# Query and key tiles transposed by 32×32 VectorE blocks and a DRAM round trip instead of TensorE, with SP weight loads interleaved into the step order

A Trainium2 kernel in raw Bass, reviewed for correctness before it was run.

## The reference

~~~python
import math
import jax, jax.numpy as jnp
from jax import lax
import numpy as np
D_MODEL = 1024
BATCH = 1
SEQ = 1024
DEPTH = 1
PLE_DIM = 256
D_RNN = 1280
RNN_BLOCKS = 10
RNN_BLOCK_W = D_RNN // RNN_BLOCKS
CONV_W = 4
LRU_C = 8.0
HEAD_DIM = 128
HEADS_PER_GROUP = 4
ATTN_PATTERNS = ((128, 1), (512, 4), (2048, 16))
N_GROUPS = len(ATTN_PATTERNS)
ATT_W = HEADS_PER_GROUP * HEAD_DIM
QKV_W = N_GROUPS * 3 * ATT_W
N_BRANCH = 2
N_IN = 2 * D_RNN + QKV_W + ATT_W + N_BRANCH * D_MODEL
ROPE_THETA = 10000.0
EPS = 1e-6
OFF_Z_RNN = D_RNN
OFF_QKV = 2 * D_RNN
OFF_Z_ATT = OFF_QKV + QKV_W
OFF_GATES = OFF_Z_ATT + ATT_W
kernel_name = "hybrid_rglru_dilated_attn_block"
def rms_norm(x, gain):
    xf = x.astype(jnp.float32)
    var = jnp.mean(xf * xf, axis=-1, keepdims=True)
    return (xf * lax.rsqrt(var + EPS) * gain.astype(jnp.float32)).astype(x.dtype)
def rope(t, cos, sin):
    t1, t2 = jnp.split(t.astype(jnp.float32), 2, axis=-1)
    c = cos[None, :, None, None, :]
    s = sin[None, :, None, None, :]
    return jnp.concatenate([t1 * c - t2 * s, t2 * c + t1 * s], axis=-1).astype(t.dtype)
def causal_depthwise_conv(x, w, b):
    s = x.shape[1]
    xp = jnp.pad(x, ((0, 0), (CONV_W - 1, 0), (0, 0)))
    y = b[None, None, :]
    for k in range(CONV_W):
        y = y + w[k][None, None, :] * xp[:, k:k + s]
    return y
def rg_lru(x, w_a, b_a, w_x, b_x, lam):
    b, s, _ = x.shape
    xf = x.astype(jnp.float32)
    xb = xf.reshape(b, s, RNN_BLOCKS, RNN_BLOCK_W)
    r = jax.nn.sigmoid(jnp.einsum('bsni,nij->bsnj', xb, w_a.astype(jnp.float32)).reshape(b, s, D_RNN) + b_a.astype(jnp.float32))
    i = jax.nn.sigmoid(jnp.einsum('bsni,nij->bsnj', xb, w_x.astype(jnp.float32)).reshape(b, s, D_RNN) + b_x.astype(jnp.float32))
    log_a = -LRU_C * r * jax.nn.softplus(-lam.astype(jnp.float32))[None, None, :]
    a = jnp.exp(log_a)
    mult = jnp.sqrt(-jnp.expm1(2.0 * log_a))
    mult = mult.at[:, 0].set(1.0)
    u = mult * (i * xf)
    def combine(left, right):
        a_l, u_l = left
        a_r, u_r = right
        return a_l * a_r, a_r * u_l + u_r
    _, h = lax.associative_scan(combine, (a, u), axis=1)
    return h.astype(x.dtype)
def dilated_window_attention(q, k, v, window, dilation):
    b, s, h, hd = q.shape
    blk = window // dilation
    sub_len = s // dilation
    n_blk = -(-sub_len // blk)
    padded = n_blk * blk
    def sub(t):
        return t.reshape(b, sub_len, dilation, h, hd)
    qb = jnp.pad(sub(q), ((0, 0), (0, padded - sub_len), (0, 0), (0, 0), (0, 0)))
    qb = qb.reshape(b, n_blk, blk, dilation, h, hd)
    def key_blocks(t):
        tp = jnp.pad(sub(t), ((0, 0), (blk, padded - sub_len), (0, 0), (0, 0), (0, 0)))
        prev = tp[:, :padded].reshape(b, n_blk, blk, dilation, h, hd)
        cur = tp[:, blk:].reshape(b, n_blk, blk, dilation, h, hd)
        return jnp.concatenate([prev, cur], axis=2)
    kb = key_blocks(k)
    vb = key_blocks(v)
    scores = jnp.einsum('bnqchd,bnkchd->bnchqk', qb, kb,
                        preferred_element_type=jnp.float32) * (hd ** -0.5)
    qi = jnp.arange(blk)[:, None]
    kj = jnp.arange(2 * blk)[None, :]
    dist = qi + blk - kj
    key_pos = jnp.arange(n_blk)[:, None, None] * blk + kj[None] - blk
    valid = ((dist >= 0) & (dist <= blk))[None] & (key_pos >= 0)
    scores = jnp.where(valid[None, :, None, None], scores, -jnp.inf)
    m = jnp.max(scores, axis=-1, keepdims=True)
    e = jnp.exp(scores - m)
    den = jnp.sum(e, axis=-1)
    o = jnp.einsum('bnchqk,bnkchd->bnqchd', e, vb.astype(jnp.float32))
    o = o / jnp.moveaxis(den, -1, 2)[..., None]
    lse = jnp.moveaxis(m[..., 0] + jnp.log(den), -1, 2)
    o = o.reshape(b, padded, dilation, h, hd)[:, :sub_len].reshape(b, s, h, hd)
    lse = lse.reshape(b, padded, dilation, h)[:, :sub_len].reshape(b, s, h)
    return o, lse
def setup_inputs(seed: int = 0) -> dict:
    key = jax.random.key(seed)
    ks = jax.random.split(key, 24)
    f32 = jnp.float32
    def nrm(k, shape, scale):
        return jax.random.normal(k, shape, f32) * scale
    u = jax.random.uniform(ks[9], (DEPTH, D_RNN), f32, minval=0.9, maxval=0.999)
    return {
        "x": nrm(ks[0], (BATCH, SEQ, D_MODEL), 1.0),
        "p": nrm(ks[1], (DEPTH, BATCH, SEQ, PLE_DIM), 1.0),
        "norm_mix": 1.0 + nrm(ks[2], (DEPTH, D_MODEL), 0.02),
        "w_in": nrm(ks[3], (DEPTH, D_MODEL, N_IN), D_MODEL ** -0.5),
        "b_in": nrm(ks[4], (DEPTH, N_IN), 0.01),
        "conv_w": nrm(ks[5], (DEPTH, CONV_W, D_RNN), CONV_W ** -0.5),
        "conv_b": nrm(ks[6], (DEPTH, D_RNN), 0.01),
        "w_rg_a": nrm(ks[7], (DEPTH, RNN_BLOCKS, RNN_BLOCK_W, RNN_BLOCK_W), RNN_BLOCK_W ** -0.5),
        "b_rg_a": nrm(ks[8], (DEPTH, D_RNN), 0.01),
        "w_rg_x": nrm(ks[10], (DEPTH, RNN_BLOCKS, RNN_BLOCK_W, RNN_BLOCK_W), RNN_BLOCK_W ** -0.5),
        "b_rg_x": nrm(ks[11], (DEPTH, D_RNN), 0.01),
        "lru_lambda": jnp.log(u) - jnp.log1p(-u),
        "q_norm": 1.0 + nrm(ks[12], (DEPTH, N_GROUPS, HEAD_DIM), 0.02),
        "k_norm": 1.0 + nrm(ks[13], (DEPTH, N_GROUPS, HEAD_DIM), 0.02),
        "w_o_rnn": nrm(ks[14], (DEPTH, D_RNN, D_MODEL), D_RNN ** -0.5),
        "w_o_att": nrm(ks[15], (DEPTH, ATT_W, D_MODEL), ATT_W ** -0.5),
        "w_out": nrm(ks[16], (DEPTH, D_MODEL, D_MODEL), D_MODEL ** -0.5),
        "norm_ple": 1.0 + nrm(ks[17], (DEPTH, D_MODEL), 0.02),
        "w_ple_gate": nrm(ks[18], (DEPTH, D_MODEL, D_MODEL), D_MODEL ** -0.5),
        "b_ple_gate": nrm(ks[19], (DEPTH, D_MODEL), 0.01),
        "w_ple": nrm(ks[20], (DEPTH, PLE_DIM, D_MODEL), PLE_DIM ** -0.5),
    }
def reference(x, p, norm_mix, w_in, b_in, conv_w, conv_b, w_rg_a, b_rg_a, w_rg_x, b_rg_x,
              lru_lambda, q_norm, k_norm, w_o_rnn, w_o_att, w_out, norm_ple, w_ple_gate,
              b_ple_gate, w_ple):
    b, s, _ = x.shape
    pos = jnp.arange(s, dtype=jnp.float32)
    inv_freq = ROPE_THETA ** (-jnp.arange(0, HEAD_DIM, 2, dtype=jnp.float32) / HEAD_DIM)
    ang = pos[:, None] * inv_freq[None, :]
    cos, sin = jnp.cos(ang), jnp.sin(ang)
    for layer in range(DEPTH):
        hn = rms_norm(x, norm_mix[layer])
        proj = jnp.einsum('bsd,dn->bsn', hn, w_in[layer]) + b_in[layer]
        x_rnn = proj[..., :OFF_Z_RNN]
        z_rnn = proj[..., OFF_Z_RNN:OFF_QKV]
        qkv = proj[..., OFF_QKV:OFF_Z_ATT]
        z_att = proj[..., OFF_Z_ATT:OFF_GATES]
        gates = jax.nn.sigmoid(proj[..., OFF_GATES:].reshape(b, s, N_BRANCH, D_MODEL))
        xc = causal_depthwise_conv(x_rnn, conv_w[layer], conv_b[layer])
        h_rnn = rg_lru(xc, w_rg_a[layer], b_rg_a[layer], w_rg_x[layer], b_rg_x[layer], lru_lambda[layer])
        y_rnn = h_rnn * jax.nn.silu(z_rnn)
        qkv = qkv.reshape(b, s, N_GROUPS, 3, HEADS_PER_GROUP, HEAD_DIM)
        q = rms_norm(qkv[:, :, :, 0], q_norm[layer][:, None, :])
        k = rms_norm(qkv[:, :, :, 1], k_norm[layer][:, None, :])
        v = qkv[:, :, :, 2]
        q = rope(q, cos, sin)
        k = rope(k, cos, sin)
        outs, lses = [], []
        for g, (window, dilation) in enumerate(ATTN_PATTERNS):
            o_g, lse_g = dilated_window_attention(q[:, :, g], k[:, :, g], v[:, :, g], window, dilation)
            outs.append(o_g)
            lses.append(lse_g)
        wts = jax.nn.softmax(jnp.stack(lses, axis=0), axis=0)
        att = jnp.sum(wts[..., None] * jnp.stack(outs, axis=0), axis=0)
        att = att.astype(x.dtype).reshape(b, s, ATT_W)
        y_att = att * jax.nn.silu(z_att)
        yr = jnp.einsum('bsc,cd->bsd', y_rnn, w_o_rnn[layer])
        ya = jnp.einsum('bsc,cd->bsd', y_att, w_o_att[layer])
        merged = gates[:, :, 0] * yr + gates[:, :, 1] * ya
        x = x + jnp.einsum('bsd,de->bse', merged, w_out[layer])
        pe = jnp.einsum('bsk,kd->bsd', p[layer], w_ple[layer])
        pg = jax.nn.sigmoid(jnp.einsum('bsd,de->bse', rms_norm(x, norm_ple[layer]), w_ple_gate[layer]) + b_ple_gate[layer])
        x = x + pg * pe
    return x
_drawn_inputs = setup_inputs
def setup_inputs(seed=0):
    import zlib
    import numpy as np
    out = dict(_drawn_inputs(seed))
    spreads = {}
    factors = {'norm_mix': 8.0,
     'b_in': 8.0,
     'conv_b': 24.238,
     'b_rg_a': 64.0,
     'b_rg_x': 64.0,
     'q_norm': 8.0,
     'k_norm': 8.0,
     'norm_ple': 64.0,
     'b_ple_gate': 64.0,
     'p': 3.089,
     'w_ple_gate': 4.625,
     'w_ple': 3.092}
    for name, (base, spread) in spreads.items():
        noise = np.random.default_rng([zlib.crc32(name.encode()), seed]).standard_normal(out[name].shape)
        drawn = base * np.exp(spread * noise) if base else spread * noise
        out[name] = __import__('jax').numpy.asarray(drawn.astype(out[name].dtype))
    for name, factor in factors.items():
        out[name] = (out[name] * factor).astype(out[name].dtype)
    return out
~~~

## The kernel before

This version passed the check below.

Parts that the change does not touch are left out, as marked.

~~~python
from contextlib import ExitStack
import numpy as np
import concourse.bass as bass
from concourse import mybir
F32 = mybir.dt.float32
F32R = mybir.dt.float32r
ALU = mybir.AluOpType
ACT = mybir.ActivationFunctionType
P = 128
S = 1024
D = 1024
HALF = 512
NT = S // P
KD = D // P
RNN = 1280
NJ = RNN // P
CONV = 4
LRU_C = 8.0
HEADS = 4
GROUPS = 3
PLE = 256
KP = PLE // P
HD = 128
UNITS = GROUPS * HEADS
CHUNK = 4
CHUNKS = UNITS * 3 // CHUNK
SLOTS_Q = CHUNKS * NT
EPS = 1e-6
SCALE = float(HD) ** -0.5
MASKED = -1.0e30
CLASSES = (1, 4, 8)
OFF_Z_RNN = RNN
OFF_QKV = 2 * RNN
OFF_Z_ATT = OFF_QKV + GROUPS * 3 * HEADS * HD
OFF_GATES = OFF_Z_ATT + HEADS * HD
RNN_BLOCKS = 2 * KD + 2
PIECES_RNN = NJ * RNN_BLOCKS // 4
PIECES_QKV = CHUNKS * KD
PIECES_TAIL = (HEADS * KD + 2 * KD * KD + KD * HEADS + KD * NJ) // 4 + 2 * KD + 2 * (KD + KP)
RAW = 4
RING = 16
RING_Q = 12
FIRST_QKV = PIECES_RNN
FIRST_TAIL = FIRST_QKV + PIECES_QKV
PIECES = FIRST_TAIL + PIECES_TAIL
PIECES_Z = (2 * KD + HEADS) * KD // 4
FIRST_O = FIRST_TAIL + PIECES_Z
def ring_slot(p):
    if p < FIRST_QKV:
        return p % RING
    if p < FIRST_O:
        return (p - FIRST_QKV) % RING_Q
    return (p - FIRST_O) % RING
def slot_before(p):
    return max((o for o in range(p) if ring_slot(o) == ring_slot(p)), default=None)
Z_MAIN = [(kind, t, h) for kind, t in [("gate", t) for t in range(11)]
          + [("z", 0), ("gate", 11), ("z", 1), ("gate", 12), ("z", 2), ("gate", 13), ("z", 3)]
          + [("gate", t) for t in range(14, 16)] for h in range(2)]
TILES = UNITS * NT
FIRST_ORDER = (0, 2, 1, 3)
LAST_FIRST = 3
def rnn_done(n):
    return FIRST_ORDER.index(n) + 1 if n < 4 else n + 1
START = [("norm", t) for t in range(4)] + [("hn", n) for n in range(6)] + [("norm", 4), ("hn", 6), ("hn", 7)] \
    + [("norm", t) for t in range(5, NT)] + [("hn", n) for n in range(KD, 2 * KD)]
LAG_T, LAG_QK, LAG_ET, LAG_PV = 2, 4, 5, 6
STEPS = TILES + LAG_PV
FIRST_STEP, STEP_BLOCKS = 90, 6
STEP_AT = {FIRST_STEP + STEP_BLOCKS * A: A for A in range(STEPS)}
def main_order():
    order = []
    for K in range(1, KD * (SLOTS_Q + len(Z_MAIN)) + 1):
        if K % KD == 0:
            order.append(("slot", K // KD - 1))
        if K in STEP_AT:
            order.append(("step", STEP_AT[K]))
    return order
MAIN_ORDER = main_order()
Q_STAT = 15
P_CUT = (2, 4)
WARM = 16
SOFTPLUS_AT = 12
N_A = 4 * NJ
N_Z = N_A + SLOTS_Q
N_O = N_Z + len(Z_MAIN)
N_W = N_O + 3 * 2 * KD
N_P = N_W + 2 * NT
def o_step(i):
    stage, r = divmod(i, 2 * KD)
    h, d = divmod(r, KD) if stage == 2 else (r % 2, r // 2)
    return stage, d, h
# ... lines 92 to 94 left out
def has_prev(g, tile):
    return prev_tile(g, tile) is not None
def last_reader(g, tile):
    lag = (1, HEADS, NT)[g]
    return tile + lag if tile + lag < NT else tile
# ... lines 100 to 102 left out
PERM_FIRST, PERM_FREE = 19, 23
PERM_BLOCKS = [(h, i) for h in range(2) for i in range(2 * KD)]
PERM_PIECE = {FIRST_QKV + 2 * KD + RING_Q: 0, FIRST_QKV + 3 * KD + RING_Q: 1}
# ... lines 106 to 109 left out
def parts_in(c):
    g, r = divmod(c, 3)
    return [(HEADS * g + (CHUNK * r + b) // 3, (CHUNK * r + b) % 3, b) for b in range(CHUNK)]
def chunk_sources(c):
    g, r = divmod(c, 3)
    u, col = HEADS * g + CHUNK * r // 3, CHUNK * r % 3 * HD
# ... lines 116 to 133 left out
def build_layer(nc, a):
    stack = ExitStack()
    with stack:
        def sem(name):
            return stack.enter_context(nc.semaphore(name))
# ... lines 139 to 141 left out
        H, RW = 0, 69632
        R = RW + RAW * HALF * 4
        E = R + RING_Q * 2 * HALF * 4
        X = R + RING * 2 * HALF * 4
        C = X + 67584
# ... lines 147 to 209 left out
        NA = 5
# ... lines 211 to 226 left out
        bank = [stack.enter_context(nc.psum_tensor(f"bank{i}", [P, HALF], F32)) for i in range(8)]
        def hn_part(w, k, h):
            return hn[:, 1 + 2 * k + w].rearrange("p (q h i) -> p h q i", q=4, h=2)[:, h]
        def perm_part(w, k, h):
            return hn[:, 2 * k + w].rearrange("p (c n i) -> p n c i", c=4, n=2)[:, h]
        def by_tile(t):
            return t.rearrange("p (q i) -> p q i", q=4)
        def start_bank(n):
            return bank[(4, 5, 6, 7, 1, 3)[n % 6]]
        y_dram = nc.dram_tensor("y_dram", (NJ, 2, P, S), F32, kind="Internal").ap()
        o_dram = nc.dram_tensor("o_dram", (UNITS, P, S), F32, kind="Internal").ap()
        gate_dram = nc.dram_tensor("gate_dram", (2 * KD, P, S), F32, kind="Internal").ap()
        stat_dram = nc.dram_tensor("stat_dram", (2, TILES, P), F32, kind="Internal").ap()
        mw_dram = nc.dram_tensor("mw_dram", (GROUPS, HEADS * NT, P), F32, kind="Internal").ap()
        raw_in = [sem(f"raw_in{i}") for i in range(RAW)]
        hi_cut = sem("hi_cut")
        w_ready = sem("w_ready")
        w_used = sem("w_used")
        consts_in = sem("consts_in")
        chan_in = sem("chan_in")
        x_in = [sem(f"x_in{t}") for t in range(NT)]
        vec_step = sem("vec_step")
        act_step = sem("act_step")
        consts_set = sem("consts_set")
        warm_set = sem("warm_set")
# ... lines 252 to 270 left out
        r_done = sem("r_done")
        rg_read = sem("rg_read")
        a2_done = sem("a2_done")
        g_done = sem("g_done")
# ... lines 275 to 277 left out
        y_cut = sem("y_cut")
        y_out = sem("y_out")
        acon_in = sem("acon_in")
        gq_in = sem("gq_in")
        perm_done = sem("perm_done")
        cs_in = [sem("cs_in0"), sem("cs_in1")]
        cs_neg = [sem("cs_neg0"), sem("cs_neg1")]
        bq_in = [sem("bq_in0"), sem("bq_in1")]
        qkv_done = sem("qkv_done")
        sq_done = sem("sq_done")
        std_done = sem("std_done")
        qkr_done = sem("qkr_done")
        tq_done = sem("tq_done")
        qkT_done = sem("qkT_done")
        qk_done = sem("qk_done")
        max_done = sem("max_done")
        exp_done = sem("exp_done")
        et_done = sem("et_done")
        etc_done = sem("etc_done")
        pv_done = sem("pv_done")
        ot_done = sem("ot_done")
        o_out = [sem("o_out0"), sem("o_out1")]
        statT_done = sem("statT_done")
        stat_set = sem("stat_set")
        stat_out = sem("stat_out")
        rows_in = sem("rows_in")
# ... lines 304 to 365 left out
        def _(sp):
            def load(s, src):
                sp.dma_start(raw[:, s], src).then_inc(raw_in[s], 16)
            for t in range(4):
                sp.dma_start(x_nat[:, t], a["x"][t * P:(t + 1) * P, :]).then_inc(x_in[t], 16)
            for dst, src in ((ident, "ident"), (gain_mix, "gain_mix")):
                sp.dma_start(dst[:], a[src]).then_inc(consts_in, 16)
            for s in range(RAW):
                load(s, a["w_rnn_s"][s])
            for t in range(4, NT):
                sp.dma_start(x_nat[:, t], a["x"][t * P:(t + 1) * P, :]).then_inc(x_in[t], 16)
            for dst, src in ((bias_in, "bias_in"), (chan, "chan")):
                sp.dma_start(dst[:], a[src]).then_inc(chan_in, 16)
            sp.dma_start(spare_first[:, :, 0], chunk_bias(0).rearrange("p (q i) -> p q i", q=4)).then_inc(bq_in[0], 16)
            for p in range(RAW, PIECES):
                sp.wait_ge(w_ready, p + 1 - RAW)
                if p < FIRST_QKV:
                    load(p % RAW, a["w_rnn_s"][p])
                elif p < FIRST_TAIL:
                    c, k = divmod(p - FIRST_QKV, KD)
                    for u, col, width, dst in chunk_sources(c):
                        sp.dma_start(raw[:, p % RAW, dst:dst + width], a["w_qkv_s"][u * KD + k, :, col:col + width]
                                     ).then_inc(raw_in[p % RAW], 16)
                else:
                    load(p % RAW, a["w_tail_s"][p - FIRST_TAIL])
        @block.gpsimd
        def _(pool):
            steps = [0]
            def pool_link(ins):
                steps[0] += 1
                ins.then_inc(pool_step, 1)
                pool.wait_ge(pool_step, steps[0])
            def softplus():
                G = nc.gpsimd
                pool.wait_ge(lam_ratio, 1)
                q, z, z2, sr, mx = (sp_t[:, i] for i in (2, 3, 4, 5, 0))
                pool_link(G.tensor_tensor(z2, z, z, ALU.mult))
                pool_link(G.tensor_scalar(sr, z2, 1.0 / 15, 1.0 / 13, ALU.mult, ALU.add))
                for odd in (11, 9, 7, 5, 3, 1):
                    pool_link(G.tensor_tensor(q, sr, z2, ALU.mult))
                    pool_link(G.tensor_scalar(sr, q, 1.0 / odd, None, ALU.add))
                pool_link(G.tensor_tensor(q, sr, z, ALU.mult))
                pool_link(G.tensor_scalar(mx, chan[:, 7], -1.0, 0.0, ALU.mult, ALU.max))
                pool_link(G.tensor_scalar(q, q, 2.0, None, ALU.mult))
                pool_link(G.tensor_tensor(sr, q, mx, ALU.add))
                pool_link(G.tensor_scalar(c_pos[:], sr, LRU_C, None, ALU.mult))
                G.tensor_scalar(c_neg[:], sr, -LRU_C, None, ALU.mult).then_inc(c_done, 1)
            nc.gpsimd.memset(warm[:], 0.0).then_inc(warm_set, 1)
            nc.gpsimd.memset(eps_t[:], EPS).then_inc(consts_set, 1)
            def lo_part(p):
                pool.wait_ge(hi_cut, p + 1)
                nc.gpsimd.tensor_tensor(ring[:, ring_slot(p), 1], raw[:, p % RAW],
                                        ring[:, ring_slot(p), 0].bitcast(F32), ALU.subtract).then_inc(w_ready, 1)
            def hi_part(p):
                nc.gpsimd.tensor_scalar(ring[:, ring_slot(p), 0], raw[:, p % RAW], 1.0, 1.0,
                                        ALU.mult, ALU.mult).then_inc(hi_cut, 1)
            def permute_hn(h):
# ... lines 423 to 426 left out
                    pool.wait_ge(proj_done, N_A + PERM_FREE + 1)
                    pool.wait_ge(sq_done, PERM_FREE)
                for m in range(2 * KD * h, 2 * KD * (h + 1)):
                    i = PERM_BLOCKS[m][1]
                    if i:
                        pool.wait_ge(perm_done, m)
                    dst = hn[:, i].rearrange("p (c n q i) -> p n c q i", c=4, n=2, q=4)[:, h]
                    src = hn[:, 1 + i].bitcast(F32).rearrange("p (q n i c) -> p n c q i", q=4, n=2, c=4)[:, h]
                    nc.gpsimd.tensor_scalar(dst, src, 1.0, 1.0, ALU.mult, ALU.mult).then_inc(perm_done, 1)
            for p in range(PIECES):
                if p in PERM_PIECE:
                    permute_hn(PERM_PIECE[p])
                pool.wait_ge(raw_in[p % RAW], raw_count(p))
                if slot_before(p) is not None:
                    pool.wait_ge(w_used, slot_before(p) + 1)
                if p == FIRST_O:
                    pool.wait_ge(pv_done, TILES)
                if p >= 1:
                    lo_part(p - 1)
                if p == SOFTPLUS_AT:
                    softplus()
                hi_part(p)
            lo_part(PIECES - 1)
        @block.scalar
        def _(act):
            steps = [0]
            def act_link(ins):
                steps[0] += 1
                ins.then_inc(act_step, 1)
                act.wait_ge(act_step, steps[0])
            act.wait_ge(consts_set, 1)
            act_link(nc.scalar.activation(std_x[:, 0:1], eps_t[:], ACT.Sqrt))
            for what, i in START:
                if what == "norm":
                    act.wait_ge(x_in[i], 16)
                    act_link(nc.scalar.activation(x_junk[:], x_nat[:, i], ACT.Square, accum_out=ssq_x[:, i:i + 1]))
# ... lines 463 to 482 left out
            for j in range(NJ + 1):
                if j >= 1:
# ... lines 485 to 487 left out
                    for h in range(2):
                        act.wait_ge(proj_done, rnn_done(4 * i + 2 + h))
                        nc.scalar.activation(sgbuf[:, i % 2, h * HALF:(h + 1) * HALF], bank[2 + h][:], ACT.Sigmoid,
                                             bias=bias_in[:, NJ + i:NJ + i + 1]).then_inc(z_sig, 1)
                if j < NJ:
                    if j >= 2:
# ... lines 494 to 503 left out
                if j >= 1:
# ... lines 505 to 511 left out
                    for h in range(2):
# ... lines 513 to 515 left out
                        nc.scalar.activation(ibuf[:, i % 2, hs], bank[6 + h][:], ACT.Sigmoid,
                                             bias=chan[:, 6, i:i + 1]).then_inc(rg_read, 1)
                    act.wait_ge(r_done, 2 * i + 2)
                    nc.scalar.activation(tbuf[:], rbuf[:], ACT.Tanh, scale=c_pos[:, i:i + 1])
# ... lines 520 to 525 left out
            spill_y(NJ - 1)
            act.wait_ge(y_done, NJ)
            act.dma_start(bias_qkv[:, 1], chunk_bias(1)).then_inc(bq_in[1], 16)
            def load_gains(g, n):
# ... lines 530 to 535 left out
            def load_cossin(g, half):
                ts = slice(half * NT // 2, (half + 1) * NT // 2)
                old = slice(half, NT, 2) if g == 1 else ts
                act.dma_start(cossin[:, ts, 0:2], a["cossin"][g][:, old]).then_inc(cs_in[half], 16)
            def negate_sin(g, half):
                ts = slice(half * NT // 2, (half + 1) * NT // 2)
                act.wait_ge(cs_in[half], 16 * (g + 1))
                nc.scalar.activation(cossin[:, ts, 2], cossin[:, ts, 1], ACT.Copy, scale=-1.0).then_inc(cs_neg[half], 1)
            for half in range(2):
                load_cossin(0, half)
            def squares(T):
                c, s = divmod(T, NT)
                act.wait_ge(qkv_done, T + 1)
# ... lines 549 to 556 left out
                if s == NT - 1:
                    act.wait_ge(sq_done, T + 1)
                    units = units_after(c)
                    if units[-1] >= HEADS:
                        act.wait_ge(qkr_done, (units[-1] - HEADS) * NT + 1)
                    hs = slice(units[0] % HEADS, units[-1] % HEADS + 1)
                    nc.scalar.activation(std_qk[:, hs].rearrange("p u a b -> p (u a b)"),
# ... lines 564 to 568 left out
            def attention(A):
                if A == 0:
                    for half in range(2):
                        negate_sin(0, half)
                for half in range(2):
                    g, r = divmod(A - 1 + (NT // 2) * (1 - half), HEADS * NT)
                    if r == 0 and 1 <= g < GROUPS:
                        act.wait_ge(qkr_done, A - 1)
                        load_cossin(g, half)
                        if g == 2 and half == 0:
                            load_gains(2, 1)
                    if r == 1 and 1 <= g < GROUPS:
                        negate_sin(g, half)
                g = A - LAG_T
                if 0 <= g < TILES:
                    act.wait_ge(tq_done, g + 1)
                    if g >= NT:
                        old = g - NT
                        act.wait_ge(qk_done, old - old % NT + last_reader(old // (HEADS * NT), old % NT) + 1)
                    s = g % NT
                    nc.scalar.activation(qkT[:, :, s * P:(s + 1) * P],
                                         bank[4][:, 0:2 * P].rearrange("p (w q) -> p w q", w=2),
                                         ACT.Copy).then_inc(qkT_done, 1)
                g = A - LAG_QK
                if 0 <= g < TILES:
                    grp, tile = g // (HEADS * NT), g % NT
                    c0 = 0 if has_prev(grp, tile) else P
                    col = stat_column(g)
                    act.wait_ge(max_done, g + 1)
                    nc.scalar.activation(scores[:, g % 2, c0:], scores[:, g % 2, c0:], ACT.Exp, scale=-1.0,
                                         bias=neg_max[:, col:col + 1], accum_out=den[:, col:col + 1]
                                         ).then_inc(exp_done, 1)
                g = A - LAG_ET
                if 0 <= g < TILES:
                    grp, tile = g // (HEADS * NT), g % NT
                    c0 = 0 if has_prev(grp, tile) else P
                    act.wait_ge(et_done, g + 1)
                    if g >= 2:
                        act.wait_ge(pv_done, g - 1)
                    nc.scalar.activation(probsT[:, g % 2, c0:], bank[6][:, c0:2 * P], ACT.Copy).then_inc(etc_done, 1)
                g = A - LAG_PV
                if 0 <= g < TILES:
                    pair, b = divmod(g, 2)
                    act.wait_ge(pv_done, g + 1)
                    if pair >= 2 and b == 0:
                        act.wait_ge(o_out[pair % 2], 16 * (pair // 2))
                    nc.scalar.activation(o_buf[:, pair % 2, b * P:(b + 1) * P], bank[7][:, 0:P],
                                         ACT.Copy).then_inc(ot_done, 1)
                    if b:
                        act.wait_ge(ot_done, g + 1)
# ... lines 619 to 625 left out
            for what, G in MAIN_ORDER:
# ... lines 627 to 655 left out
                if q == Q_STAT + 5:
                    act.wait_ge(mw_out, 16 * (1 + 2 * HEADS))
                    for r in range(2):
                        act.wait_ge(o_out[r], 16 * TILES // 4)
                loads = range(0)
                if q == Q_STAT + 5:
# ... lines 662 to 676 left out
                if kind == "gate":
                    i = 2 * t + h
                    if i == 0:
                        act.wait_ge(qkv_done, SLOTS_Q)
                    if i >= 2:
                        act.wait_ge(gate_out[i % 2], 16 * (i // 2))
# ... lines 683 to 704 left out
            for i in range(3 * n_stage):
# ... lines 706 to 723 left out
                if i < 2 * (NA + 3):
                    k, w = divmod(i, 2)
                    dst, ready = (yra[:, k, w], yra_in) if k < NA else (yrb[:, k - NA, w], yrb_in)
                    act.dma_start(dst.bitcast(F32), y_dram[k, w]).then_inc(ready, 16)
                if i >= 2 * n_stage:
                    _, d, h = o_step(i)
                    act.wait_ge(o_evac, i + 1)
                    act.wait_ge(vec_sum, i - 2 * n_stage + 1)
                    nc.scalar.activation(m_hi[:, d, h * HALF:(h + 1) * HALF], g_in[i % 3][:],
                                         ACT.Copy).then_inc(m_hi_done, 1)
            act.wait_ge(proj_done, N_W)
            act.dma_start(pT[:], a["p_t"].rearrange("(k p) s -> p k s", p=P)).then_inc(p_in, 16)
# ... lines 736 to 738 left out
            for t in range(NT):
# ... lines 740 to 744 left out
                if t in P_CUT:
                    k = P_CUT.index(t)
                    act.wait_ge(p_in, 16)
                    nc.scalar.activation(pT_hi[:, k], pT[:, k], ACT.Copy).then_inc(pT_hi_done, 1)
            act.wait_ge(pT_lo_done, KP)
            act.dma_start(bias_ple[:], a["bias_ple"].to_broadcast([P, D])).then_inc(bple_in, 16)
            def xgT_hi(t):
                act.wait_ge(xgT_done, t + 1)
                for b in range(2):
                    nc.scalar.activation(m_hi[:, 4 * b:4 * b + 4, t * P:(t + 1) * P],
                                         bank[4 + b][:].rearrange("p (k q) -> p k q", k=4),
                                         ACT.Copy).then_inc(xgT_hi_done, 1)
            for t in range(NT):
                act.wait_ge(x2_done, NT + t + 1)
# ... lines 759 to 780 left out
        def _(dve):
            steps = [0]
            def link(ins):
                steps[0] += 1
                ins.then_inc(vec_step, 1)
                dve.wait_ge(vec_step, steps[0])
            V = nc.vector
# ... lines 788 to 803 left out
            link(V.tensor_tensor(tap_bias[:], bias_in[:, 0:NJ], chan[:, CONV - 1], ALU.mult))
            V.tensor_tensor(tap_bias[:], tap_bias[:], chan[:, 4], ALU.add).then_inc(tap_set, 1)
            dve.wait_ge(lam_exp, 1)
            link(V.tensor_scalar(sp_t[:, 2], sp_t[:, 1], 2.0, None, ALU.add))
            link(V.reciprocal(sp_t[:, 4], sp_t[:, 2]))
            V.tensor_tensor(sp_t[:, 3], sp_t[:, 1], sp_t[:, 4], ALU.mult).then_inc(lam_ratio, 1)
            def take_qkv(T):
# ... lines 811 to 814 left out
                if c >= 3:
                    last = max(u for u, x, _ in parts_in(c - 3) if x == 2)
                    dve.wait_ge(pv_done, last * NT + last_reader(c // 3 - 1, s) + 1)
                V.tensor_tensor(qkv[:, c % 3, s], by_tile(bank[(N_A + T) % 4][:]),
                                by_tile(bias_qkv[:, c % 2]) if c else spare_first[:, :, 0],
                                ALU.add).then_inc(qkv_done, 1)
            for j in range(NJ + 1):
                if j >= 1:
                    i = j - 1
                    for h in range(2):
                        dve.wait_ge(z_sig, 2 * i + 1 + h)
                        hs = slice(h * HALF, (h + 1) * HALF)
                        V.scalar_tensor_tensor(sgbuf[:, i % 2, hs], bank[2 + h][:], bias_in[:, NJ + i:NJ + i + 1],
                                               sgbuf[:, i % 2, hs], ALU.add, ALU.mult).then_inc(sz_done, 1)
                if j < NJ:
                    b = j % 2
# ... lines 831 to 848 left out
                if j >= 1:
                    i = j - 1
                    b = i % 2
                    dve.wait_ge(rg_read, 2 * i + 2)
                    link(V.tensor_tensor(ibuf[:, b], ibuf[:, b], xc[:, b], ALU.mult))
                    dve.wait_ge(a2_done, i + 1)
                    V.scalar_tensor_tensor(tbuf[:], a2buf[:], 1.0, tbuf[:], ALU.add, ALU.mult).then_inc(g_done, 1)
                    if j == NJ:
                        take_qkv(0)
# ... lines 858 to 871 left out
                    V.tensor_tensor(y_lo[:], ibuf[:, b], y_hi[:].bitcast(F32), ALU.subtract).then_inc(y_cut, 1)
            dve.wait_ge(y_cut, NJ)
            def merge_step(i):
                hd, g = divmod(i, GROUPS)
# ... lines 876 to 896 left out
            def attention(A):
                g = A - LAG_QK
                if 0 <= g < TILES:
                    grp, tile = g // (HEADS * NT), g % NT
                    c0 = 0 if has_prev(grp, tile) else P
                    dve.wait_ge(qk_done, g + 1)
                    if g >= 2:
                        dve.wait_ge(et_done, g - 1)
                    V.tensor_tensor_reduce(out=scores[:, g % 2, c0:], in0=bank[5][:, c0:2 * P],
                                           in1=masks[:, c0:2 * P] if grp < 2 else masks[:, 2 * P:],
                                           scale=-SCALE,
                                           scalar=3.0e38, op0=ALU.add, op1=ALU.min,
                                           accum_out=neg_max[:, stat_column(g):stat_column(g) + 1]
                                           ).then_inc(max_done, 1)
                g = A
                if g < TILES:
                    u, s = divmod(g, NT)
                    grp = u // HEADS
                    if g == 0:
                        dve.wait_ge(acon_in, 32)
                        dve.wait_ge(y_out, 32 * NJ)
                    if s == 0:
                        dve.wait_ge(std_done, std_count(u))
                        link(V.reciprocal(rstd_qk[:].rearrange("p a b -> p (a b)"),
                                          std_qk[:, u % HEADS].rearrange("p a b -> p (a b)")))
                    if u % HEADS == 0 and s % (NT // 2) == 0:
                        dve.wait_ge(cs_neg[s // (NT // 2)], grp + 1)
                        dve.wait_ge(gq_in, 16 if grp < 2 else 32)
                    for w in range(2):
                        c, b = part_of(u, w)
                        ins = V.scalar_tensor_tensor(qkn[:, w].rearrange("p a b -> p (a b)"),
                                                     qkv[:, c % 3, s, b], rstd_qk[:, s, w:w + 1],
                                                     gain_qk[:, grp % 2, w], ALU.mult, ALU.mult)
                    link(ins)
                    if g >= 2:
                        dve.wait_ge(tq_done, g - 1)
                    rot = qkr[:, g % 2]
                    cs4 = cossin[:, s, 0].unsqueeze(1).unsqueeze(1).to_broadcast([P, 2, 2, HD // 2])
                    sn4 = cossin[:, s, 1:3].unsqueeze(1).to_broadcast([P, 2, 2, HD // 2])
                    V.tensor_tensor(rot, qkn[:], cs4, ALU.mult)
                    link(V.tensor_tensor(qks[:, :, ::-1], qkn[:], sn4, ALU.mult))
                    V.tensor_tensor(rot, rot, qks[:], ALU.add).then_inc(qkr_done, 1)
            for what, G in MAIN_ORDER:
                if what == "step":
                    attention(G)
                    continue
                if G < SLOTS_Q:
                    if G >= 3:
                        take_qkv(G)
                    continue
                q = G - SLOTS_Q
                if q == Q_STAT:
                    dve.wait_ge(statT_done, 2)
                    V.tensor_copy(stats[:].rearrange("p a b -> p (a b)"), bank[4][0:96, 0:2 * P]).then_inc(stat_set, 1)
                if q == Q_STAT + 2:
# ... lines 952 to 957 left out
                    dn = [v[:, 1] for v in view]
                    link(V.tensor_copy(merge_m[:], neg[0]))
                    for g in (1, 2):
                        link(V.tensor_tensor(nat(merge_m[:], g), nat(merge_m[:], g), neg[g], ALU.min))
# ... lines 962 to 974 left out
                if Z_MAIN[q][0] == "z":
# ... lines 976 to 982 left out
                    V.scalar_tensor_tensor(z_buf[:, t % 2, hs], bank[n % 4][:],
                                           bias_in[:, OFF_Z_ATT // P + t:OFF_Z_ATT // P + t + 1],
                                           z_buf[:, t % 2, hs], ALU.add, ALU.mult).then_inc(za_done, 1)
                    if h == 1:
                        dve.wait_ge(za_done, 2 * t + 2)
# ... lines 988 to 996 left out
            for i in range(3 * n_stage):
# ... lines 998 to 1005 left out
                else:
                    V.tensor_tensor(gt, bank[n % 4][:], gt, ALU.mult).then_inc(o_evac, 1)
                    dve.wait_ge(o_evac, i + 1)
                    if stage == 1:
                        V.tensor_tensor(msum[:, d, hs], msum[:, d, hs], gt, ALU.add).then_inc(m_sum, 1)
                    else:
                        V.tensor_tensor(gt, msum[:, d, hs], gt, ALU.add).then_inc(vec_sum, 1)
                        dve.wait_ge(m_hi_done, i - 2 * n_stage + 1)
                        V.tensor_tensor(m_lo[:, d, hs], gt, m_hi[:, d, hs].bitcast(F32),
# ... lines 1015 to 1022 left out
            for i in range(2 * NT):
# ... lines 1024 to 1028 left out
                hs = slice(eh * HALF, (eh + 1) * HALF)
                V.tensor_tensor(x2[t][:, hs], bank[n % 4][:], x2[t][:, hs], ALU.add).then_inc(x2_done, 1)
                if i in P_CUT:
                    k = P_CUT.index(i)
# ... lines 1033 to 1046 left out
            for i in range(2 * NT + 1):
                if i < 2 * NT:
# ... lines 1049 to 1052 left out
                    if i >= 3:
                        dve.wait_ge(fin_out[i % 3], 16 * (i // 3))
                    V.tensor_tensor(fin[i % 3][:], bank[n % 4][:], bias_ple[:, hs], ALU.add).then_inc(pre_done, 1)
                if i < 2:
                    xgT_lo(NT - 2 + i)
                if i >= 1:
# ... lines 1059 to 1065 left out
                    dve.wait_ge(pe_mul, m + 1)
                    V.tensor_tensor(fin[m % 3][:], fin[m % 3][:], x2[t][:, hs], ALU.add).then_inc(fin_done, 1)
        @block.tensor
        def _(pe):
            T = nc.tensor
            seen = [0]
            def need(p):
                if p + 1 > seen[0]:
                    pe.wait_ge(w_ready, p + 1)
                    seen[0] = p + 1
            used = [0]
            def passes(out, lhs, rhs, first, last):
                ins = T.matmul(out, lhs[0], rhs[0], start=first, stop=False)
                if used[0]:
# ... lines 1080 to 1119 left out
            def first_groups(n):
                h = n % 2
                def moving(k):
                    for m in within.get((n, k), ()):
                        input_transposes(m)
                    pe.wait_ge(hn_lo_done, h * KD + max(k + 1, 4 * h))
                    return hn_half(h)(k)
                return moving
# ... lines 1128 to 1138 left out
            def gate_products(j):
                if j == 0:
                    pe.wait_ge(hn_lo_done, 2 * KD)
                else:
                    pe.wait_ge(rg_read, 2 * j)
                for h in range(2):
                    pe.wait_ge(xc_cut, 2 * j + h + 1)
# ... lines 1146 to 1155 left out
            def bank_free(n):
                if n >= 4:
                    pe.wait_ge(*evacuated(n - 4))
            for j in range(NJ):
                for r in FIRST_ORDER if j == 0 else range(4):
                    n = 4 * j + r
                    w, h = divmod(r, 2)
                    bank_free(n)
                    transposed(n, RNN_BLOCKS * j + w * KD, KD, first_groups(n) if j == 0 else hn_half(h), h == 1)
                    if (j, r) == (1, 0):
                        gate_products(0)
                if j >= 1:
                    gate_products(j)
            def attention(A):
                g = A - LAG_T
                if 0 <= g < TILES:
                    if g == 0:
                        pe.wait_ge(rg_read, 2 * NJ)
                    pe.wait_ge(qkr_done, g + 1)
                    if g >= 1:
                        pe.wait_ge(qkT_done, g)
                    for w in range(2):
                        ins = T.transpose(bank[4][:, w * P:(w + 1) * P],
                                          qkr[:, g % 2, w].rearrange("p a b -> p (a b)"), ident[:])
                    ins.then_inc(tq_done, 1)
                g = A - LAG_QK
                if 0 <= g < TILES:
                    grp, tile = g // (HEADS * NT), g % NT
                    prev = has_prev(grp, tile)
                    pe.wait_ge(qkT_done, g + 1)
                    if g >= 1:
                        pe.wait_ge(max_done, g)
                    keys = qkT[:, 1, (prev_tile(grp, tile) if prev and grp == 0 else tile) * P:(tile + 1) * P]
                    if prev and grp == 1:
                        keys = qkT[:, 1].rearrange("p (n c q) -> p c n q", n=2, c=4)[:, tile % 4]
                    T.matmul(bank[5][:, 0 if prev else P:2 * P], qkT[:, 0, tile * P:(tile + 1) * P],
                             keys, start=True, stop=True).then_inc(qk_done, 1)
                g = A - LAG_ET
                if 0 <= g < TILES:
                    grp, tile = g // (HEADS * NT), g % NT
                    pe.wait_ge(exp_done, g + 1)
                    if g >= 1:
                        pe.wait_ge(etc_done, g)
                    for b in ((0, 1) if has_prev(grp, tile) else (1,)):
                        ins = T.transpose(bank[6][:, b * P:(b + 1) * P], scores[:, g % 2, b * P:(b + 1) * P], ident[:])
                    ins.then_inc(et_done, 1)
                g = A - LAG_PV
                if 0 <= g < TILES:
                    grp, tile = g // (HEADS * NT), g % NT
                    c, vb = part_of(g // NT, 2)
# ... lines 1206 to 1220 left out
            for G in range(SLOTS_Q):
# ... lines 1222 to 1225 left out
                for k in range(KD):
# ... lines 1227 to 1231 left out
                    if k == KD - 1:
                        ins.then_inc(proj_done, 1)
                        used[0] = int(s == NT - 1)
                    elif s == NT - 1:
                        ins.then_inc(w_used, 1)
                    if KD * G + k + 1 in STEP_AT:
                        attention(STEP_AT[KD * G + k + 1])
            def step_after(q):
                def after_block(b):
                    if KD * (SLOTS_Q + q) + b + 1 in STEP_AT:
                        attention(STEP_AT[KD * (SLOTS_Q + q) + b + 1])
                return after_block
            for q, (kind, t, h) in enumerate(Z_MAIN):
                n = N_Z + q
                bank_free(n)
                transposed(n, 4 * FIRST_TAIL + (q // 2) * KD, KD, perm_half(h), h == 1, step_after(q))
                if q == Q_STAT:
                    pe.wait_ge(max_done, TILES)
                    pe.wait_ge(exp_done, TILES)
                    pe.wait_ge(qkT_done, TILES)
                    for w, st in enumerate((neg_max, den)):
                        T.transpose(bank[4][0:TILES, w * P:(w + 1) * P], st[:], ident[:]).then_inc(statT_done, 1)
            first = 4 * FIRST_TAIL + (len(Z_MAIN) // 2) * KD
            for stage, blocks in enumerate((HEADS, NA, NA)):
                if stage == 0:
                    pe.wait_ge(ya_done, HEADS)
                elif stage == 1:
                    pe.wait_ge(yra_in, 16 * 2 * NA)
                else:
                    pe.wait_ge(yrb_in, 16 * 2 * 3)
                    pe.wait_ge(yrc_in, 16 * 2)
                for i in range(stage * 2 * KD, (stage + 1) * 2 * KD):
# ... lines 1264 to 1305 left out
            for i in range(2 * NT):
# ... lines 1307 to 1318 left out
                if eh == 0 and t < 2:
                    xg_transposes(NT - 2 + t)
def blocks(w, col):
    return [w[k * P:(k + 1) * P, col:col + P] for k in range(w.shape[0] // P)]
def in_pieces(parts):
# ... lines 1324 to 1346 left out
def kernel(**inputs):
# ... lines 1348 to 1394 left out
    aps = {k[3:]: nc.dram_tensor(k, v.shape, mybir.dt.from_np(v.dtype), kind="ExternalInput").ap()
           for k, v in arrays.items()}
    aps["out"] = nc.dram_tensor("out", (S, D), F32, kind="ExternalOutput").ap()
# ... lines 1398 to 1401 left out
~~~

## The change

The change takes the q/k transposes off TensorE and their PSUM evacuation off ScalarE. VectorE transposes each rotated tile in 32×32 squares. SP then stores the squares to `turn_dram` and reads them back, rearranged, into `qkT`. SP now walks `MAIN_ORDER`, loading weight pieces just far enough ahead of each slot, and GpSimd cuts each low part before it waits for the next raw piece, so the new DMAs do not stall the projections.

~~~diff
--- before.py
+++ after.py
@@ -28,8 +28,10 @@
 EPS = 1e-6
 SCALE = float(HD) ** -0.5
 MASKED = -1.0e30
 CLASSES = (1, 4, 8)
+QUAD = 32
+QUADS = P // QUAD
 OFF_Z_RNN = RNN
 OFF_QKV = 2 * RNN
 OFF_Z_ATT = OFF_QKV + GROUPS * 3 * HEADS * HD
 OFF_GATES = OFF_Z_ATT + HEADS * HD
@@ -62,9 +64,9 @@
 def rnn_done(n):
     return FIRST_ORDER.index(n) + 1 if n < 4 else n + 1
 START = [("norm", t) for t in range(4)] + [("hn", n) for n in range(6)] + [("norm", 4), ("hn", 6), ("hn", 7)] \
     + [("norm", t) for t in range(5, NT)] + [("hn", n) for n in range(KD, 2 * KD)]
-LAG_T, LAG_QK, LAG_ET, LAG_PV = 2, 4, 5, 6
+LAG_QK, LAG_ET, LAG_PV = 4, 5, 6
 STEPS = TILES + LAG_PV
 FIRST_STEP, STEP_BLOCKS = 90, 6
 STEP_AT = {FIRST_STEP + STEP_BLOCKS * A: A for A in range(STEPS)}
 def main_order():
@@ -75,8 +77,13 @@
         if K in STEP_AT:
             order.append(("step", STEP_AT[K]))
     return order
 MAIN_ORDER = main_order()
+def loaded_after(G):
+    if G < SLOTS_Q:
+        c, s = divmod(G, NT)
+        return FIRST_QKV + KD * (c + 1) + (0 if s < 1 else KD // 2 if s < 3 else KD)
+    return FIRST_TAIL + max(KD, G - SLOTS_Q + 11)
 Q_STAT = 15
 P_CUT = (2, 4)
 WARM = 16
 SOFTPLUS_AT = 12
@@ -235,8 +242,9 @@
             return bank[(4, 5, 6, 7, 1, 3)[n % 6]]
         y_dram = nc.dram_tensor("y_dram", (NJ, 2, P, S), F32, kind="Internal").ap()
         o_dram = nc.dram_tensor("o_dram", (UNITS, P, S), F32, kind="Internal").ap()
         gate_dram = nc.dram_tensor("gate_dram", (2 * KD, P, S), F32, kind="Internal").ap()
+        turn_dram = nc.dram_tensor("turn_dram", (4, 2 * QUADS, QUAD, QUADS, QUAD), F32, kind="Internal").ap()
         stat_dram = nc.dram_tensor("stat_dram", (2, TILES, P), F32, kind="Internal").ap()
         mw_dram = nc.dram_tensor("mw_dram", (GROUPS, HEADS * NT, P), F32, kind="Internal").ap()
         raw_in = [sem(f"raw_in{i}") for i in range(RAW)]
         hi_cut = sem("hi_cut")
@@ -286,10 +294,10 @@
         qkv_done = sem("qkv_done")
         sq_done = sem("sq_done")
         std_done = sem("std_done")
         qkr_done = sem("qkr_done")
-        tq_done = sem("tq_done")
-        qkT_done = sem("qkT_done")
+        turn_out = [sem("turn_out0"), sem("turn_out1")]
+        qkT_in = [sem("qkT_in0"), sem("qkT_in1")]
         qk_done = sem("qk_done")
         max_done = sem("max_done")
         exp_done = sem("exp_done")
         et_done = sem("et_done")
@@ -376,19 +384,46 @@
                 sp.dma_start(x_nat[:, t], a["x"][t * P:(t + 1) * P, :]).then_inc(x_in[t], 16)
             for dst, src in ((bias_in, "bias_in"), (chan, "chan")):
                 sp.dma_start(dst[:], a[src]).then_inc(chan_in, 16)
             sp.dma_start(spare_first[:, :, 0], chunk_bias(0).rearrange("p (q i) -> p q i", q=4)).then_inc(bq_in[0], 16)
-            for p in range(RAW, PIECES):
-                sp.wait_ge(w_ready, p + 1 - RAW)
-                if p < FIRST_QKV:
-                    load(p % RAW, a["w_rnn_s"][p])
-                elif p < FIRST_TAIL:
-                    c, k = divmod(p - FIRST_QKV, KD)
-                    for u, col, width, dst in chunk_sources(c):
-                        sp.dma_start(raw[:, p % RAW, dst:dst + width], a["w_qkv_s"][u * KD + k, :, col:col + width]
-                                     ).then_inc(raw_in[p % RAW], 16)
-                else:
-                    load(p % RAW, a["w_tail_s"][p - FIRST_TAIL])
+            def load_pieces(first, end):
+                for p in range(first, end):
+                    sp.wait_ge(w_ready, p + 1 - RAW)
+                    if p < FIRST_QKV:
+                        load(p % RAW, a["w_rnn_s"][p])
+                    elif p < FIRST_TAIL:
+                        c, k = divmod(p - FIRST_QKV, KD)
+                        for u, col, width, dst in chunk_sources(c):
+                            sp.dma_start(raw[:, p % RAW, dst:dst + width], a["w_qkv_s"][u * KD + k, :, col:col + width]
+                                         ).then_inc(raw_in[p % RAW], 16)
+                    else:
+                        load(p % RAW, a["w_tail_s"][p - FIRST_TAIL])
+                return max(first, end)
+            def turn_tile(g):
+                r, s = g % 2, g % NT
+                squares = turn_dram[g % 4]
+                sp.wait_ge(qkr_done, g + 1)
+                if g >= 4:
+                    sp.wait_ge(qkT_in[r], 16 * ((g - 4) // 2 + 1))
+                for i in range(QUADS):
+                    sp.dma_start(squares[:, :, i].rearrange("b i j -> i b j"),
+                                 qkr[i * QUAD:(i + 1) * QUAD, r].rearrange("p w a b -> p (w a b)").rearrange(
+                                     "p (b j) -> p b j", j=QUAD)).then_inc(turn_out[r], 16)
+                sp.wait_ge(turn_out[r], 16 * QUADS * (g // 2 + 1))
+                if g >= NT:
+                    old = g - NT
+                    sp.wait_ge(qk_done, old - old % NT + last_reader(old // (HEADS * NT), old % NT) + 1)
+                sp.dma_start(qkT[:, :, s * P:(s + 1) * P],
+                             squares.rearrange("(w b) i a j -> (b i) w (a j)", w=2)).then_inc(qkT_in[r], 16)
+            loaded = load_pieces(RAW, FIRST_QKV + KD)
+            for what, G in MAIN_ORDER:
+                if what == "slot":
+                    loaded = load_pieces(loaded, loaded_after(G))
+                elif G < TILES:
+                    turn_tile(G)
+                if (what, G) == ("step", TILES - 1):
+                    break
+            load_pieces(loaded, PIECES)
         @block.gpsimd
         def _(pool):
             steps = [0]
             def pool_link(ins):
@@ -435,15 +470,15 @@
                     nc.gpsimd.tensor_scalar(dst, src, 1.0, 1.0, ALU.mult, ALU.mult).then_inc(perm_done, 1)
             for p in range(PIECES):
                 if p in PERM_PIECE:
                     permute_hn(PERM_PIECE[p])
+                if p >= 1:
+                    lo_part(p - 1)
                 pool.wait_ge(raw_in[p % RAW], raw_count(p))
                 if slot_before(p) is not None:
                     pool.wait_ge(w_used, slot_before(p) + 1)
                 if p == FIRST_O:
                     pool.wait_ge(pv_done, TILES)
-                if p >= 1:
-                    lo_part(p - 1)
                 if p == SOFTPLUS_AT:
                     softplus()
                 hi_part(p)
             lo_part(PIECES - 1)
@@ -578,18 +613,8 @@
                         if g == 2 and half == 0:
                             load_gains(2, 1)
                     if r == 1 and 1 <= g < GROUPS:
                         negate_sin(g, half)
-                g = A - LAG_T
-                if 0 <= g < TILES:
-                    act.wait_ge(tq_done, g + 1)
-                    if g >= NT:
-                        old = g - NT
-                        act.wait_ge(qk_done, old - old % NT + last_reader(old // (HEADS * NT), old % NT) + 1)
-                    s = g % NT
-                    nc.scalar.activation(qkT[:, :, s * P:(s + 1) * P],
-                                         bank[4][:, 0:2 * P].rearrange("p (w q) -> p w q", w=2),
-                                         ACT.Copy).then_inc(qkT_done, 1)
                 g = A - LAG_QK
                 if 0 <= g < TILES:
                     grp, tile = g // (HEADS * NT), g % NT
                     c0 = 0 if has_prev(grp, tile) else P
@@ -921,22 +946,26 @@
                                           std_qk[:, u % HEADS].rearrange("p a b -> p (a b)")))
                     if u % HEADS == 0 and s % (NT // 2) == 0:
                         dve.wait_ge(cs_neg[s // (NT // 2)], grp + 1)
                         dve.wait_ge(gq_in, 16 if grp < 2 else 32)
+                    if g >= 1:
+                        dve.wait_ge(qkr_done, g)
                     for w in range(2):
                         c, b = part_of(u, w)
                         ins = V.scalar_tensor_tensor(qkn[:, w].rearrange("p a b -> p (a b)"),
                                                      qkv[:, c % 3, s, b], rstd_qk[:, s, w:w + 1],
                                                      gain_qk[:, grp % 2, w], ALU.mult, ALU.mult)
                     link(ins)
                     if g >= 2:
-                        dve.wait_ge(tq_done, g - 1)
+                        dve.wait_ge(turn_out[g % 2], 16 * QUADS * (g // 2))
                     rot = qkr[:, g % 2]
                     cs4 = cossin[:, s, 0].unsqueeze(1).unsqueeze(1).to_broadcast([P, 2, 2, HD // 2])
                     sn4 = cossin[:, s, 1:3].unsqueeze(1).to_broadcast([P, 2, 2, HD // 2])
                     V.tensor_tensor(rot, qkn[:], cs4, ALU.mult)
                     link(V.tensor_tensor(qks[:, :, ::-1], qkn[:], sn4, ALU.mult))
-                    V.tensor_tensor(rot, rot, qks[:], ALU.add).then_inc(qkr_done, 1)
+                    link(V.tensor_tensor(qkn[:], rot, qks[:], ALU.add))
+                    V.transpose(rot.rearrange("p w a b -> p (w a b)"), qkn[:].rearrange("p w a b -> p (w a b)")
+                                ).then_inc(qkr_done, 1)
             for what, G in MAIN_ORDER:
                 if what == "step":
                     attention(G)
                     continue
@@ -1166,24 +1195,15 @@
                         gate_products(0)
                 if j >= 1:
                     gate_products(j)
             def attention(A):
-                g = A - LAG_T
-                if 0 <= g < TILES:
-                    if g == 0:
-                        pe.wait_ge(rg_read, 2 * NJ)
-                    pe.wait_ge(qkr_done, g + 1)
-                    if g >= 1:
-                        pe.wait_ge(qkT_done, g)
-                    for w in range(2):
-                        ins = T.transpose(bank[4][:, w * P:(w + 1) * P],
-                                          qkr[:, g % 2, w].rearrange("p a b -> p (a b)"), ident[:])
-                    ins.then_inc(tq_done, 1)
                 g = A - LAG_QK
                 if 0 <= g < TILES:
                     grp, tile = g // (HEADS * NT), g % NT
                     prev = has_prev(grp, tile)
-                    pe.wait_ge(qkT_done, g + 1)
+                    if g == 0:
+                        pe.wait_ge(rg_read, 2 * NJ)
+                    pe.wait_ge(qkT_in[g % 2], 16 * (g // 2 + 1))
                     if g >= 1:
                         pe.wait_ge(max_done, g)
                     keys = qkT[:, 1, (prev_tile(grp, tile) if prev and grp == 0 else tile) * P:(tile + 1) * P]
                     if prev and grp == 1:
@@ -1247,9 +1267,8 @@
                 transposed(n, 4 * FIRST_TAIL + (q // 2) * KD, KD, perm_half(h), h == 1, step_after(q))
                 if q == Q_STAT:
                     pe.wait_ge(max_done, TILES)
                     pe.wait_ge(exp_done, TILES)
-                    pe.wait_ge(qkT_done, TILES)
                     for w, st in enumerate((neg_max, den)):
                         T.transpose(bank[4][0:TILES, w * P:(w + 1) * P], st[:], ident[:]).then_inc(statT_done, 1)
             first = 4 * FIRST_TAIL + (len(Z_MAIN) // 2) * KD
             for stage, blocks in enumerate((HEADS, NA, NA)):
~~~

## The check

The check is the build for the chip, then a run in the instruction-level simulator with its race detector on. The run must end, and the outputs must be finite and agree with the reference within bounds. The ways it can end:

A. it passes
B. a data race: two accesses to the same memory (SBUF, PSUM or DRAM) that nothing orders, a PSUM bank conflict among them
C. a semaphore race: a wait that different increments can meet, or an increment or clear that is not ordered with a wait and can change what the wait sees
D. deadlock or hang: instructions wait on each other for ever, whether the build finds the cycle, the simulator stops, or the run times out
E. NaN or inf turns up in an output or on the way
F. wrong values: finite, but they differ from the reference by more than the check allows
G. a read of memory that was never written or still holds another tile's data, or an access out of bounds
H. the build refuses the kernel: no space, an operand or instruction that the hardware rules do not allow, or a check of the builder such as low-precision accumulation
I. the chip stops the program with an error

## The review, before the run

**Layout.** After `V.transpose`, `qkr[32i+jj, 32b+ii]` holds token 32i+ii and dimension 32b+jj. The store puts it at `squares[b, jj, i, ii]`. The read `"(w b) i a j -> (b i) w (a j)"` has partition stride 128 (32·128 = 4096, so b and i merge) and 128 contiguous tokens. The result is `qkT[dim, w, token]`, which is correct. The Trainium skill, page "VectorE: DVE Perf Modes", confirms that this transpose works on independent 32×32 blocks.

**qkn, qks, qkr on VectorE.** The add into `qkn` is linked before the transpose reads it. The next tile's write of `qkn` waits `dve.wait_ge(qkr_done, g)`. Overwriting `qkr[:, g % 2]` waits `turn_out[g % 2]` at 64·(g//2), which is every store of the earlier tiles of that parity. Safe.

**turn_out.** Four stores of 16 make 64 per tile. SP waits 64·(g//2+1) before it goes on, so two tiles' stores never overlap. The wait needs all four increments, so their order does not matter. Safe. The four stores write disjoint elements, interleaved in address.

**qkT overwritten.** The `last_reader` wait on `qk_done` is carried over from ScalarE to SP unchanged. For first use, `qkr_done` carries VectorE's `y_out`, `std_done` and `proj_done` waits. Safe as far as the shown lines go.

**PSUM.** Bank 4 loses its attention use. The `rg_read` guard moves to the first QK product, ahead of banks 5, 6 and 7, and still precedes the statistics transposes. Safe.

**Deadlock.** At step A, PE needs only pieces of the current chunk. `loaded_after` has already issued them: after slot (c−1, 7) the bound is 8(c+1) pieces. Loading the last piece, 8c+15, at slot (c, 3) needs piece 8c−1 released, which PE does in slot (c, 0). In the tail, piece q+10 needs piece q−6. `lo_part(p - 1)` now precedes the `raw_in` wait, so the last loaded piece becomes ready without a further load. `permute_hn(0)` and `permute_hn(1)` wait on slots whose steps SP has already passed. No cycle found.

**qkT_in, the least trusted place.** There are two semaphores, chosen by g % 2, but the DRAM buffer has four slots and PE consumes tile g at step g+4. Before tile g's transfers, SP waits only for tile g−4:

`sp.wait_ge(qkT_in[r], 16 * ((g - 4) // 2 + 1))`

- For tile 2 there is no such wait. SP issues the `qkT` read of tile 0 on `qkT_in[0]`, later that of tile 2 on the same semaphore, and nothing has shown that tile 0 landed.
- PE at step 4 waits `qkT_in[0] >= 16` for tile 0. SP at tile 4 waits for the same 16 before reusing DRAM slot 0. Tile 2's increments can meet either wait, alone or mixed with tile 0's.
- Other chains do not help. SP reaches tile g+2's read through `qkr_done` g+3. VectorE at that step has waited only for `qk_done` of tile g−2, which proves the arrival of tile g−2. `turn_out` proves stores, not reads back. The `qk_done` waits for reuse reach at most tile g−2. Weight waits reach older PE work.
- Tile g's arrival is first observed at step g+4, two steps after the second increment source was issued.

The page "DMA: Bandwidth & Descriptors" in the Trainium skill says that one queue does not complete in order and asks for one semaphore per in-flight slot. Elsewhere `x_in` per tile, `raw_in` per slot, and `o_out` and `gate_out` waited on before reuse keep to that. Four semaphores indexed g % 4, or a wait for tile g−2's arrival before the next read, would close it. Steps lie six blocks apart, so the values may well come out right in a run. The missing order remains.

**Types and numerics.** The declaration of `qkT` is not shown. If it were float32r, the SP DMA would be a cast and be refused. One unsplit product for the scores suggests plain float32. Transposing does not change values.

Chances: A 19%, B 9%, C 60%, D 4%, E 0.5%, F 1.5%, G 1%, H 4.5%, I 0.5%.

Forecast: C

## The result

The version passed the check.

## An earlier try

An earlier version of this change deadlocked:

~~~text
DeadlockException: Deadlock detected!
simulate(): machine quiescent with 12 timeline(s) still parked — deadlock:
  core 0 I-14717: parked on DeviceAcquire { device: Engine { engine: DVE, component: WAIT_STAGE }, role: OTHER, parts: DeviceParts { mask: 65535, mode: 0 } }
  core 0 I-1870: parked on SemWait { wait: SyncWait { sync_type: semaphore, id: 106, ant_name: Some("w_used"), wait_mode: sem_ge_imm, wait_value: Some(54), wait_reg: None }, receive_overhead_ns: 8 }
  core 0 I-3158: parked on SemWait { wait: SyncWait { sync_type: semaphore, id: 158, ant_name: Some("qkv_done"), wait_mode: sem_ge_imm, wait_value: Some(14), wait_reg: None }, receive_overhead_ns: 4 }
  core 0 I-318: parked on SemWait { wait: SyncWait { sync_type: semaphore, id: 105, ant_name: Some("w_ready"), wait_mode: sem_ge_imm, wait_value: Some(65), wait_reg: None }, receive_overhead_ns: 0 }
  core 0 I-5470: parked on SemWait { wait: SyncWait { sync_type: semaphore, id: 163, ant_name: Some("turn_out1"), wait_mode: sem_ge_imm, wait_value: Some(64), wait_reg: None }, receive_overhead_ns: 7 }
[cut]
~~~

From that version to this one:

~~~diff
--- before.py
+++ after.py
@@ -465,25 +465,25 @@
                     i = PERM_BLOCKS[m][1]
                     if i:
                         pool.wait_ge(perm_done, m)
                     dst = hn[:, i].rearrange("p (c n q i) -> p n c q i", c=4, n=2, q=4)[:, h]
                     src = hn[:, 1 + i].bitcast(F32).rearrange("p (q n i c) -> p n c q i", q=4, n=2, c=4)[:, h]
                     nc.gpsimd.tensor_scalar(dst, src, 1.0, 1.0, ALU.mult, ALU.mult).then_inc(perm_done, 1)
             for p in range(PIECES):
                 if p in PERM_PIECE:
                     permute_hn(PERM_PIECE[p])
+                if p >= 1:
+                    lo_part(p - 1)
                 pool.wait_ge(raw_in[p % RAW], raw_count(p))
                 if slot_before(p) is not None:
                     pool.wait_ge(w_used, slot_before(p) + 1)
                 if p == FIRST_O:
                     pool.wait_ge(pv_done, TILES)
-                if p >= 1:
-                    lo_part(p - 1)
                 if p == SOFTPLUS_AT:
                     softplus()
                 hi_part(p)
             lo_part(PIECES - 1)
         @block.scalar
         def _(act):
             steps = [0]
             def act_link(ins):
                 steps[0] += 1
~~~

## Which parts matter

Each of these was run through the same check:

- the change without its part at lines 380 to 439 (from `for p in range(RAW, PIECES):`) of the kernel before: deadlocked ("DeadlockException: Deadlock detected! / simulate(): machine quiescent with 37 timeline(s) still parked — deadlock: /   core 0 I-1466: parked on SemWait { wait: SyncWait { sync_type: semaphore, id: 125, ant_name: Some("xT_done"), wait_mode: sem_ge_imm, wait_value: Some(7), wait_reg: None }, receive_overhead_ns: 8 }")

## Why

**`qkT_in`: two read-backs on one semaphore.** Tiles g and g+2 share `qkT_in[g % 2]`, and the first wait on tile g's own count comes later than the issue of tile g+2. The order comes from SP's own code.

Between the two read-backs SP issues the stores of tiles g+1 and g+2 and stops at `sp.wait_ge(turn_out[r], 16 * QUADS * (g // 2 + 1))` for each. These stores go out on the same queue, behind tile g's read-back.

The Trainium skill's "DMA: Bandwidth & Descriptors" says a semaphore increment lands only after every earlier write of that DMA engine. As written, a store's slowest dim is 32 on both sides and the read-back's is 128, so each uses all 16 engines. A full store count therefore implies that tile g's data and increments have landed before tile g+2's read-back is issued.

The race detector accepted the code. No run shows whether it did so by this rule. By the same rule, a store confined to few engines would leave the other engines uncovered, and a store issued from another queue would not be known to come behind the read-back on each engine (neither was run).

**Deadlock, decided by the earlier try.** There `lo_part(p - 1)` stood after the waits. The numbers identify the cycle (`FIRST_QKV` = 45):

- Pool is at p = 65, parked on `w_used` ≥ 54, which is the release of piece 53. `lo_part(64)` stood behind that wait, so `w_ready` stayed at 64.
- SP is at slot 11 (K = 96), loading p = 68, which waits `w_ready` ≥ 65. `turn_tile(1)`, also at K = 96, comes after that load.
- VectorE at step 3 (K = 108) waits `turn_out1` ≥ 64 for the stores of tile 1. Slot 13 (K = 112) follows it in the code, so `qkv_done` never reaches 14.
- PE releases piece 53, the first of chunk 1, only in slot 15. Ahead of it stands `attention(5)` at K = 120, which needs tile 1 in `qkT_in[1]`. This PE wait is counted from the code; the printed report is cut.

SP waits for Pool, Pool for PE, and PE for an SP transfer behind the load. With `lo_part(p - 1)` first, `lo_part(64)` depends only on `hi_part(64)`. That needs piece 52, the last of chunk 0, which is released earlier. One piece across the chunk border makes the difference.

**The run with a part left out.** By the hunk headers, lines 380 to 439 cover the SP loop and also the point where `lo_part` was inserted. The old `lo_part`, at lines 444 and 445, lies outside. If the range takes in the insertion, the loop cuts no low parts and `w_ready` never rises. A park on `xT_done`, apparently an early semaphore, fits that. The run does not test the SP interleaving alone.

**`turn_dram`.** Slot g % 4 is rewritten only after `sp.wait_ge(qkT_in[r], 16 * ((g - 4) // 2 + 1))`. Tile 6 waits for 32, meaning tiles 0 and 2 of its parity. By the engine rule above, the full store counts of the tiles in between cover that read-back too; this wait shows it directly.

**`qkr` and `qkn`.** Tile g's rotation waits `turn_out[g % 2]` ≥ 64·(g//2), which is all earlier stores of its parity. The transpose reads `qkn` without a `link`, so `dve.wait_ge(qkr_done, g)` guards the next overwrite. The linked add separates reading `rot` from the transpose that writes it.

**`qkT` reuse.** The `last_reader` wait on `qk_done` moved from ScalarE to SP unchanged, ahead of the read-back.

**Layout.** Square b holds [dimension, token block, token]. The read-back merges b and i into 128 dimensions and a and j into 128 tokens. Swapping the block indices would give finite wrong scores (not run).

## On a chip

The simulator pass leaves open whether, on a chip, tile g's 16 increments always precede those of tile g+2 on the shared `qkT_in`. The skill's DMA page supports this if the stores in between really run on all 16 engines, behind the read-back in SP's rings; that engine count is read off the access patterns in the code and was not run. The same page warns that two transfers truly in flight on one semaphore can satisfy a wait early.

## The review in hindsight

The review forecast a semaphore race; the version passed. By the increment rule given under Why, the step that went wrong is "`turn_out` proves stores, not reads back." It assumed that a store's completion says nothing about an earlier transfer from the same queue.

In the code, tile g's read-back is issued first, then the stores of tiles g+1 and g+2, each with a full `turn_out` wait, and only then tile g+2's read-back. With all 16 engines in each store, the strongly ordered increment covers the earlier read-back. The review cited the DMA page for queues not completing in order, but did not apply that page's rule for the increment or work out the engine count. It therefore took the two read-backs to be in flight together without checking that rule.

The deadlock paragraph was right, and its key step names the order that the earlier try lacked, although there Pool was parked on `w_used` and not on `raw_in`: "`lo_part(p - 1)` now precedes the `raw_in` wait, so the last loaded piece becomes ready without a further load." The layout, `turn_out` and `qkr` arguments also stand.

## What to carry to other kernels

When two DMAs share a semaphore, first check whether they can be in flight together, that is, whether a wait between their issues shows that the first has landed. If that evidence is a later DMA's count, work out queue and engine counts: it proves nothing about engines on which the later DMA posts no increment. A semaphore per in-flight slot, or a wait on the first DMA's own count, does not lean on that argument.

When one queue carries both prefetch loads and transfers that compute needs, place each load's wait in code order against those transfers. A producer should finish the piece it holds before it waits for the next; the earlier try deadlocked on exactly that order.
